# A change to a kernel

A Trainium2 kernel in raw Bass. Each change is traced through the code before it is run; then its result is given, and at the end why.

## The inputs

From the reference program:

~~~python
D_MODEL = 1024
BATCH = 1
SEQ = 512
DEPTH = 2
N_MIXERS = 2
N_LRU_LAYERS = (DEPTH + 1) // 2
N_FOX_LAYERS = DEPTH // 2
EPS = 1e-6
LRU_WIDTH = 1536
LRU_BLOCKS = 12
LRU_BLOCK_W = LRU_WIDTH // LRU_BLOCKS
CONV_WIDTH = 4
LRU_C = 8.0
FOX_HEADS = 16
FOX_HEAD_DIM = 64
FOX_WIDTH = FOX_HEADS * FOX_HEAD_DIM
Q_BLOCK = 128
NEG_INF = -1e30
D_CONV = D_MODEL
CONV_WIDTH_2 = 3
RET_HEADS = 4
RET_QK_DIM = 128
RET_V_DIM = 256
RET_QK = RET_HEADS * RET_QK_DIM
RET_V = RET_HEADS * RET_V_DIM
CHUNK = 128
ROPE_BASE = 10000.0
D_FF = 4 * D_MODEL
MAX_START = 1024
IN_SIZES = (D_CONV, D_CONV, D_CONV, RET_QK, RET_QK, RET_V, RET_V, D_MODEL, D_MODEL)
D_IN = 3 * D_CONV + 2 * RET_QK + 2 * RET_V + 2 * D_MODEL
_drawn_inputs = setup_inputs
def setup_inputs(seed=0):
    out = dict(first_inputs(seed))
    for name, value in second_inputs(seed + 1).items():
        if name != "x":
            out[name + "_2"] = value
    return out
def setup_inputs(seed=0):
    import zlib
    import numpy as np
    out = dict(_drawn_inputs(seed))
    spreads = {}
    factors = {'lru_ba': 8.0,
     'lru_bx': 8.0,
     'ret_norm_2': 7.135,
     'norm_final_2': 8.05,
     'norm_mlp_2': 3.457}
    for name, (base, spread) in spreads.items():
        noise = np.random.default_rng([zlib.crc32(name.encode()), seed]).standard_normal(out[name].shape)
        drawn = base * np.exp(spread * noise) if base else spread * noise
        out[name] = __import__('jax').numpy.asarray(drawn.astype(out[name].dtype))
    for name, factor in factors.items():
        out[name] = (out[name] * factor).astype(out[name].dtype)
    return out
~~~

## The kernel

This version passes the check below. Parts that the changes do not touch are left out, as marked.

~~~python
import math
from contextlib import ExitStack
import numpy as np
import concourse.bass as bass
from concourse import mybir
from concourse.alu_op_type import AluOpType as ALU
F32 = mybir.dt.float32
F32R = mybir.dt.float32r
BF16 = mybir.dt.bfloat16
I32 = mybir.dt.int32
ACT = mybir.ActivationFunctionType
AX_X = mybir.AxisListType.X
P = 128
SEQ = 512
D = 1024
DT = D // P
TT = SEQ // P
EPS = 1e-6
LRU_W = 1536
LT = LRU_W // P
# ... lines 21 to 23 left out
HD = 64
CONV2 = 3
# ... lines 26 to 32 left out
CB, CC, CU, CQ, CK, CV, CG, CGA, CGB = (int(v) for v in np.cumsum(
    [0, D, D, D, RH * RQK, RH * RQK, RH * RV, RH * RV, D]))
KT = 2
CW = KT * 512
# ... lines 37 to 40 left out
V_NG = 0
V_FG = V_NG + 2 * DT
# ... lines 43 to 47 left out
V_BF = V_AP + LT
V_LAYER = V_BF + 1
L_MIX, L_MLP, L_CW, L_RN = 0, DT, 2 * DT, 2 * DT + CONV2 * DT
L_COLS = L_RN + DT
V_NF = V_LAYER + LAYERS * L_COLS
V_COLS = V_NF + DT
# ... lines 54 to 71 left out
def two_pi_parts():
    parts, rest = [], 2 * math.pi
# ... lines 74 to 79 left out
    def __init__(self, kind, chunks=0, turns=0, incs=None, **args):
        self.kind, self.chunks, self.turns, self.args = kind, chunks, turns, args
        self.incs = incs or {}
class Bind:
    def __init__(self, name, value, body):
        self.name, self.value, self.body = name, value, body
SPLIT = {"a_hi": 4, "a_lo": 4}
INCS = {
# ... lines 88 to 115 left out
    "cu": {"vec": 4},
    "cb": {"vec": 16, **SPLIT},
    "ga": {"act_out": 4},
    "merge": {"vec": 4, **SPLIT},
    "up": {"act_out": 4, **SPLIT},
# ... lines 121 to 126 stand in the diff
    def s(kind, chunks=0, turns=0, stats=False, **args):
        incs = dict(INCS[kind])
        if stats:
            for k, v in STATS.items():
                incs[k] = incs.get(k, 0) + v
            if kind in TOKEN_COLUMNS:
                incs["vec"] += TT
        if "at" in args:
            incs = {"vec": 2, "a_hi": 2, "a_lo": 2}
        if "exps" in args:
            incs["act_out"] = incs.get("act_out", 0) + 4
        if args.get("apart"):
            incs = {"act_out": DT // 2, "vec": 2}
        if kind == "fox_gate" and args["part"] == "open":
            incs = {}
        if kind == "v" and args["to"] == "ret":
            incs = {"a_hi": TT}
        if args.get("rescale"):
# ... lines 145 to 155 stand in the diff
    def open_and_close(kind, *between, chunks=4, stats=False, **args):
        n = chunks // 2
        opening = s(kind, n, 0, part="open", **args)
        opening.incs = {}
        return [opening, *between, s(kind, n, 1, stats, part="close", **args)]
    def last_product(chunks, k, gain, **args):
        first, second = norm(gain)
# ... lines 163 to 165 left out
        at = {"b": n // 2, "half": n % 2}
# ... lines 167 to 180 left out
    for n, step in enumerate(lru):
# ... lines 182 to 192 left out
    def up():
# ... lines 194 to 200 left out
    v, g_, gb, turn = s("v", 4, 1, to="ret"), s("g", 4, 1), s("gb", 4, 1), s("ret_turn", 0, 1)
    def retention(**args):
# ... lines 203 to 211 stand in the diff
    def last_quarter(*work):
        return Bind("quarter", QUARTERS - 1, [*up(), *work])
    first = Bind("layer", 0, [*retention(rescale=True), *rest(),
                              last_quarter(*last_product(4, "y", "next", scaled=True))])
    last = Bind("layer", 1, [*retention(), *rest(),
# ... lines 217 to 220 left out
    for step, after in zip(working, working[1:]):
# ... lines 222 to 231 left out
class Chunks:
    def __init__(self, items):
# ... lines 234 to 245 left out
        for chunks, seven in steps + [(AHEAD, False)]:
# ... lines 247 to 251 left out
            first, done = len(self.raw_slot), len(self.operand)
# ... lines 253 to 273 left out
class Tally:
    def __init__(self):
        self.fixed = {k: 0 for k in COUNTED}
# ... lines 277 to 280 left out
    def value(self, name, plus=0, times=1):
        return times * self.fixed[name] + plus
    def var(self, name):
        return next(v for n, v in reversed(self.loops) if n == name)
    def walk(self, items, emit):
        for item in items:
            if isinstance(item, Step):
                before = dict(self.fixed)
# ... lines 289 to 296 left out
def build(nc, stream, xT, vecs, consts, positions, outT):
# ... lines 298 to 306 left out
    with ctx:
# ... lines 308 to 311 left out
        x = sb("x", [P, DT, SEQ], F32)
        h_both = sb("h_both", [P, 2, DT, SEQ], F32R)
# ... lines 314 to 319 stand in the diff
        w_lo = sb("w_lo", [P, RING, CW], F32R)
        arena_at = nc.sbuf_base
        arena = sb("arena", [P, A_WORDS], F32)
        rms = sb("rms", [P, SEQ], F32)
        rms_col = sb("rms_col", [P, TT], F32)
        sumsq = sb("sumsq", [P, SEQ], F32)
        vec_t = sb("vec_t", [P, V_COLS], F32)
# ... lines 327 to 337 left out
        bank = [ctx.enter_context(nc.psum_tensor(f"bank{i}", [P, SEQ], F32)) for i in range(8)]
        def area(at, *shape):
            n = int(np.prod(shape))
            assert at + n <= A_WORDS
            v = arena[:, at:at + n]
            if len(shape) == 2:
                v = v.rearrange("p (a b) -> p a b", a=shape[0])
            return v
        xc = area(0, LT, SEQ)
        u_pad = area(LT * SEQ, 4, SEQ + CONV1 - 1)
        at = LT * SEQ + 4 * (SEQ + CONV1 - 1)
# ... lines 349 to 354 left out
        def halves(row):
            return row.rearrange("p (a b) -> p a b", a=2)
# ... lines 357 to 380 left out
        z_pad = area(8192, 4, SEQ + CONV2 - 1)
        tmp2 = area(8192 + 4 * (SEQ + CONV2 - 1), 2, SEQ)
        decay = area(A_TAIL, RH, SEQ)
        cos_t, sin_t = area(A_TAIL + RH * SEQ, SEQ), area(A_TAIL + RH * SEQ + SEQ, SEQ)
        up_t = area(0, 4, SEQ)
# ... lines 386 to 394 stand in the diff
        raw_sum = area(10752, SEQ)
        fold_h, fold_sq, fold_eps = small[:, 0:DT], small[:, DT:2 * DT], small[:, 2 * DT:2 * DT + 1]
        fox_t = area(6144, 4, SEQ)
# ... lines 398 to 431 left out
        hi_ready = sem("hi_ready")
        lo_ready = sem("lo_ready")
        chunk_used = sem("chunk_used")
        bank_ready = sem("bank_ready")
        evacuated = sem("evacuated")
        a_hi = sem("a_hi")
        a_lo = sem("a_lo")
        act_out = sem("act_out")
        vec = sem("vec")
# ... lines 441 to 450 left out
        summed = sem("summed")
        mixed_hi = sem("mixed_hi")
        mixed_lo = sem("mixed_lo")
# ... lines 454 to 509 left out
        def _(pe):
# ... lines 511 to 532 left out
            def product(step, tile, ready=None, tokens_out=False):
                part = step.args.get("part")
                set_ = 4 * (T.fixed["turn"] % 2)
                k_at = KT * step.args.get("done", step.chunks if part == "close" else 0)
                for c in range(step.chunks):
# ... lines 538 to 554 left out
                    for kt in range(KT):
# ... lines 556 to 563 left out
                        first = k == 0
                        last = part != "open" and c == step.chunks - 1 and kt == KT - 1
                        for n in range(4):
# ... lines 567 to 585 left out
                            if last:
                                mm.then_inc(bank_ready, 1)
                    if c < step.chunks - 1 or part == "open":
                        mm.then_inc(chunk_used, 1)
# ... lines 590 to 592 left out
            def seven_products(step):
                set_ = begin_turn()
                sevens.add(T.fixed["turn"])
                first, lent, sum_, last = (bank[set_ + n] for n in range(4))
                early_t, late_t = slice(0, SEQ // 2), slice(SEQ // 2, SEQ)
# ... lines 598 to 604 stand in the diff
                        (sum_, of_quarter(1, late_t), False, 4, None))
                for place, (to, tile, fresh, seeds, mix) in enumerate(plan):
                    slot = (T.fixed["chunk"] + place) % RING
                    pe.wait_ge(lo_ready, T.value("chunk", place + 1))
                    if mix is not None:
                        pe.wait_ge(mixed_lo, T.mark["mix"] + mix + 1)
                    if seeds:
                        pe.wait_ge(seeded, T.value("seeds", seeds))
# ... lines 613 to 623 left out
                    if place < len(plan) - 1:
                        mm.then_inc(chunk_used, 1)
                    else:
                        mm.then_inc(bank_ready, 4)
            def mix(step):
                T.mark["mix"] = T.value("mixes")
            def up(step):
# ... lines 631 to 769 left out
                def value(pair, j):
                    for hh in (2 * pair, 2 * pair + 1):
                        rows = slice(HD * (hh % 2), HD * (hh % 2) + HD)
                        mm = pe.matmul(bank[7][rows, P * j:SEQ], v_tok[:, j, hh * HD:hh * HD + HD],
                                       probs_t(hh, j), start=j == 0, stop=j == TT - 1)
                    return mm
# ... lines 776 to 842 left out
            def whole_norm(step):
                pe.wait_ge(evacuated, T.value("turn", -4, 4))
                sums, spread = norm_banks(T)
# ... lines 846 to 857 left out
            def nothing(step):
                pass
# ... lines 860 to 863 left out
            kinds = {"prep": prep, "norm": norm, "x": of_h, "gates": gates, "lru_gate": of_h,
                     "residual": of_y, "forget": forget, "fq": of_h, "fk": of_h, "v": of_h,
                     "first_head": attention, "attention": attention, "last_turn": attention,
                     "last_head": attention, "fox_gate": fox_gate, "fold": nothing, "trig": nothing,
# ... lines 868 to 874 stand in the diff
            for n in range(AHEAD + bool(step.args.get("led")), AHEAD + step.chunks):
                yield n, (T.fixed["chunk"] + n) % RING
        def up_pair(n, t):
            return up_t[:, n:n + 2, t].rearrange("p n (a b) -> p n a b", a=2)
        def bank_pair(row):
            return row.rearrange("p (n b a) -> p n a b", n=2, a=2)
        def raw_of(T, n):
            place, raw, group = chunks.operand[T.fixed["chunk"] + n]
# ... lines 883 to 890 left out
        def _(act):
# ... lines 892 to 897 left out
            def round_raw(raw, made, slot, w):
# ... lines 899 to 902 left out
                A.activation(w_hi[:, slot, w], w_raw[:, chunks.raw_slot[raw], w], ACT.Copy).then_inc(hi_ready, 1)
            def split_ahead(step):
# ... lines 905 to 907 left out
                for n, slot in [next_slot(T)] if runs_ahead(step) else split_slots(T, step):
                    if n == RING - 1 and not opened:
                        wait(act, bank_ready, T.value("turn", 0, 4))
                    else:
                        act.wait_ge(chunk_used, T.value("used", n - RING + 1))
                    round_ahead(n, slot)
            owed = []
# ... lines 915 to 927 stand in the diff
                def ahead(n):
# ... lines 929 to 966 stand in the diff
                        act.wait_ge(vec, made + n + 1)
                        hi(n, up_t[:, n, :], slot + n)
                def first_squares():
                    for n in range(2):
                        act.wait_ge(evacuated, done)
                        A.activation(up_t[:, n, :], up_t[:, n, :], ACT.Square).then_inc(act_out, 1)
                def first_highs():
                    for n in range(2):
                        act.wait_ge(act_out, outs + n + 1)
                        hi(n, up_t[:, n, :], slot + n)
# ... lines 977 to 999 stand in the diff
                    return
                if T.fixed["turn"] > 0:
                    wait(act, evacuated, T.value("turn", -4 if late else 0, 4))
                for s, name in ((vec, "vec"), (a_lo, "a_lo"), (act_out, "act_out"), (a_hi, "a_hi")):
                    wait(act, s, T.value(name, -4 if step.kind == "conv" and name == "act_out" else 0))
            def banks(n, plus=0):
                act.wait_ge(bank_ready, T.value("turn", 4 * plus + n + 1, 4))
# ... lines 1007 to 1015 left out
            def hi(n, src, slot):
                A.activation(y_hi[:, slot, :], src, ACT.Copy).then_inc(a_hi, 1)
            def prep(step):
                act.dma_start(vec_t[:, :], vecs).then_inc(vecs_in, 16)
                act.wait_ge(consts_ready, MEMSETS)
                A.activation(small[:, 79:80], eps_t[:, :], ACT.Copy)
                act.wait_ge(vecs_in, 16)
            def rates(step):
                act.wait_ge(consts_ready, CONSTS)
# ... lines 1025 to 1030 stand in the diff
                return vec_t[:, g + k:g + k + 1]
            def norm(step):
# ... lines 1033 to 1035 left out
                if step.args["part"] == 1 and not isinstance(step.args["gain"], int):
# ... lines 1037 to 1039 left out
                    for i in range(DT // 2):
                        k = DT // 2 + i
                        A.activation(h_hi[:, k, :], x[:, k, :], ACT.Copy, scale=gain_column(step, k))\
                            .then_inc(a_hi, 1)
                    return
                for i in range(DT // 2):
                    k = step.args["part"] * DT // 2 + i
                    added(i)
                    A.activation(h_hi[:, k, :], x[:, k, :], ACT.Copy, scale=gain_column(step, k))\
                        .then_inc(a_hi, 1)
# ... lines 1050 to 1079 left out
            def added(i):
# ... lines 1081 to 1246 left out
            def g_step(step):
                in_place(lambda n: sg[:, n, :], ACT.Silu)
            def gb_step(step):
                half = T.var("half")
                in_place(lambda n: m_t[:, half * 4 + n, :], ACT.Sigmoid)
            def ret_proj(step):
# ... lines 1253 to 1272 left out
            def up(step):
                set_ = 4 * (T.fixed["turn"] % 2)
                for n in range(4):
                    banks(n)
                    A.activation(halves(up_t[:, n, :]), in_order(bank[set_ + n][:, :]), ACT.Relu).then_inc(evacuated, 1)
                read, outs, slot = T.value("turn", 0, 4), T.value("act_out"), 4 * step.args["j"]
                def squares_of_all():
                    for n in PART_ORDER:
                        act.wait_ge(evacuated, read + n + 1)
                        A.activation(up_t[:, n, :], up_t[:, n, :], ACT.Square).then_inc(act_out, 1)
                def highs_of_all():
# ... lines 1284 to 1290 stand in the diff
                set_ = 4 * (T.fixed["turn"] % 2)
                to, done = (v_tok, evacuated) if step.args["to"] == "fox" else (rv_hi, a_hi)
                for t in range(TT):
                    banks(t)
                    A.activation(to[:, t, :], bank[set_ + t][:, :], ACT.Copy, scale=rms_col[:, t:t + 1])\
                        .then_inc(done, 1)
# ... lines 1297 to 1325 left out
        def _(dve):
# ... lines 1327 to 1331 left out
            def remainder(n, slot):
                place, first, group = chunks.operand[T.fixed["chunk"] + n]
# ... lines 1334 to 1341 left out
                src = raw[{B21: 3, T3: 1, B22: 2}.get(place, 0)]
# ... lines 1343 to 1361 left out
            def banks(n, plus=0):
                dve.wait_ge(bank_ready, T.value("turn", 4 * plus + n + 1, 4))
            def got(n):
                dve.wait_ge(vec, T.value("vec", n))
            def read(n):
                dve.wait_ge(evacuated, T.value("turn", n + 1, 4))
            def acted(n):
                dve.wait_ge(act_out, T.value("act_out", n))
            def the_bank(n):
                return bank[4 * (T.fixed["turn"] % 2) + n]
            def product_bank(n):
                return in_order(the_bank(n)[:, :])
            def evacuate(tile):
                for n in range(4):
                    banks(n)
                    V.tensor_tensor(halves(tile(n)), product_bank(n), halves(rms[:, :]), ALU.mult).then_inc(evacuated, 1)
# ... lines 1378 to 1428 left out
            def rates(step):
# ... lines 1430 to 1451 left out
                link(V.scalar_tensor_tensor(out=c3, in0=c2, scalar=2.0, in1=c3, op0=ALU.mult, op1=ALU.add))
                link(V.tensor_scalar(rate[:, :], c3, LRU_C / 2, None, ALU.mult))
# ... lines 1454 to 1459 stand in the diff
                return vec_t[:, g + k:g + k + 1]
            def lo_of_h(k, i, gain):
                dve.wait_ge(a_hi, T.value("a_hi", i + 1))
                V.scalar_tensor_tensor(out=h_lo[:, k, :], in0=x[:, k, :], scalar=gain,
                                       in1=h_hi[:, k, :].bitcast(F32), op0=ALU.mult,
                                       op1=ALU.subtract).then_inc(a_lo, 1)
            def add_square(k, square, last):
                acted(square)
                if k == 0:
                    V.tensor_copy(sumsq[:, :], xsq[:, 0, :]).then_inc(vec, 1)
# ... lines 1470 to 1788 left out
            def ret_out(step):
                both = [(t, hh) for t in range(TT) for hh in range(2)]
# ... lines 1791 to 1795 left out
                diff, mean, var = small[:, 48:56], small[:, 56:64], small[:, 64:72]
# ... lines 1797 to 1827 left out
            def g_step(step):
                evacuate(lambda n: sg[:, n, :])
            def gb_step(step):
# ... lines 1831 to 1835 left out
            def ret_proj(step):
                half = T.var("half")
                for n in range(4):
                    banks(n)
                    m = halves(m_t[:, half * 4 + n, :])
                    V.tensor_tensor(m, product_bank(n), m, ALU.mult).then_inc(evacuated, 1)
                if step.args.get("rescale"):
# ... lines 1843 to 1864 stand in the diff
                    vb = 8 * pair
                    if pair:
                        dve.wait_ge(a_lo, T.value("a_lo", 2))
                    for tap in range(CONV2):
                        for q in range(2):
# ... lines 1870 to 1873 left out
                            if tap == 0:
                                V.tensor_scalar(tmp2[:, q, :], z, col, None, ALU.mult).then_inc(vec, 1)
# ... lines 1876 to 1879 left out
                    for q in range(2):
# ... lines 1881 to 1884 left out
                        V.tensor_tensor(z, product_bank(n), z, ALU.mult).then_inc(evacuated, 1)
                    for q in range(2):
                        read(2 * pair + q)
                        V.tensor_tensor(tmp2[:, q, :], tmp2[:, q, :], rms[:, :], ALU.mult).then_inc(vec, 1)
                    for q in range(2):
                        n = 2 * pair + q
                        dve.wait_ge(a_hi, T.value("a_hi", n + 1))
                        V.tensor_tensor(y_lo[:, half * 4 + n, :], tmp2[:, q, :],
                                        y_hi[:, half * 4 + n, :].bitcast(F32), ALU.subtract).then_inc(a_lo, 1)
            def merge(step):
                j = step.args["j"]
                for n in range(4):
                    banks(n)
                    g = halves(ga_t[:, 4 * j + n, :])
                    V.tensor_tensor(g, product_bank(n), g, ALU.mult).then_inc(evacuated, 1)
                for n in range(4):
                    read(n)
# ... lines 1902 to 1964 stand in the diff
                                           op0=ALU.max, op1=ALU.mult).then_inc(vec, 1)
                def last_lows():
# ... lines 1967 to 1971 left out
                if step.args["paired"]:
                    ahead(10)
                    owed.extend((last_lows, first_lows))
                else:
# ... lines 1976 to 1985 stand in the diff
                    for i, n in enumerate(PART_ORDER):
# ... lines 1987 to 1993 stand in the diff
                     "residual": residual, "forget": forget, "log_sig": log_sig, "cumulate": cumulate, "fq": fq_step,
                     "fk": fk_step,
                     "first_head": attention, "attention": attention, "last_turn": attention,
                     "last_head": attention, "fox_gate": fox_gate, "fold": fold, "trig": trig,
# ... lines 1998 to 2004 stand in the diff
                    seven(step)
                    return
                closing = step.args.get("part") == "close" and step.kind in ("x", "lru_gate", "residual")
# ... lines 2008 to 2017 left out
def order_of_weights(lru_w_in, lru_wa, lru_wx, lru_w_out, fox_w_in, fox_w_out, w_in, w_conv_out,
                     w_ret_out, w_o, w_up, w_down):
    def group(w, columns, rows=None):
        w = w[rows] if rows is not None else w
        cols = np.concatenate([w[:, a:a + n] for a, n in columns], axis=1)
        return cols.reshape(-1, KT, P, 512).transpose(0, 2, 1, 3).reshape(-1, P, CW)
    def stored_by_halves(chunks):
        return chunks.reshape(-1, P, KT, 256, 2).transpose(0, 1, 2, 4, 3).reshape(-1, P, CW)
    def quarters(w):
        w = w.reshape(2, DT // 2, P, 2, 2 * P)
        return np.stack([w[k, :, :, n].transpose(1, 0, 2).reshape(P, CW) for k, n in ((0, 0), (0, 1), (1, 1), (1, 0))])
    out = []
    for step, args in flat(schedule()):
        kind = step.kind
        b = args.get("b", 0)
        half = args.get("half", 0)
        layer = args.get("layer", 0)
# ... lines 2035 to 2040 left out
        elif kind == "gates":
            blocks = slice(4 * b + 2 * half, 4 * b + 2 * half + 2)
            both = np.concatenate([lru_wa[blocks], lru_wx[blocks]])
# ... lines 2044 to 2062 left out
        elif kind in ("fq", "fk", "fox_gate") or (kind == "v" and "layer" not in args):
            at = {"fq": 0, "fk": D, "v": 2 * D, "fox_gate": 3 * D}[kind]
            out.append(group(fox_w_in, [(at + 512 * half, 512)], rows))
            if kind == "v":
                out[-1] = stored_by_halves(out[-1])
# ... lines 2068 to 2075 stand in the diff
            out.append(group(w_ret_out[layer], [(512 * half, 512)]))
        elif kind == "merge":
            out.append(group(w_conv_out[layer], [(512 * j, 512)]))
        elif kind == "up":
# ... lines 2080 to 2085 left out
    half = RQK // 2
# ... lines 2087 to 2125 left out
    args = [nc.dram_tensor(f"in_{k}", v.shape, mybir.dt.from_np(v.dtype), kind="ExternalInput").ap()
            for k, v in arrays.items()]
# ... lines 2128 to 2131 left out
~~~

## The check

Each version is built for the chip and then run in the instruction-level simulator with its race detector on. The run must end, and the outputs must be finite and agree with the reference within bounds. A version can fail by a data race, a semaphore race, a deadlock, NaN or inf, wrong values, a read of memory that it has not written, or a refusal by the build. The simulator fills memory that was never written with NaN and refuses most reads of bytes that still belong to an earlier tile.

## Change 1, to the kernel above

~~~diff
--- before.py
+++ after.py
@@ -121,6 +121,7 @@
     "mix": {"act_out": DT // 2, "sums": 12, "mixes": 2},
     "final": {"act_out": 1, "vec": 1},
 }
+SEVEN_INCS = {"up": {"vec": 4, "act_out": 2}, "cc": {"vec": 3}, "cu": {"vec": 8}}
 STATS = {"stats": 1, "sumsq_read": 1, "vec": 1}
 TOKEN_COLUMNS = ("forget", "qk")
 def schedule():
@@ -145,11 +146,13 @@
             incs["vec"] = incs.get("vec", 0) + 1 + DT
         if args.get("seven"):
             chunks = len(SEVEN)
-            incs = {**incs, "vec": 4, "act_out": 2, "seeds": 4}
+            incs = {**incs, **SEVEN_INCS[kind], "seeds": 4}
         if args.get("scaled"):
             incs["vec"] = incs.get("vec", 0) + 4
+        if kind == "mix" and args.get("rest"):
+            incs = {**incs, "sums": 16, "vec": 2}
         if args.get("mixing"):
-            incs = {**incs, "sums": 4, "mixes": 2}
+            incs = {**incs, "sums": 4 if kind == "up" else 0, "mixes": 2}
         return Step(kind, chunks, turns, incs, stats=stats, **args)
     def norm(gain):
         return [s("norm", gain=gain, part=0), s("norm", gain=gain, part=1)]
@@ -203,9 +206,12 @@
         return [s("enter"), Bind("half", 0, [s("qk", 4, 1, True), v, *scores, g_, *outs]),
                 Bind("half", 1, [v]), Bind("half", 0, [turn]), Bind("half", 1, [s("qk", 4, 1), g_, *scores]),
                 Bind("half", 0, [gb]), Bind("half", 1, [*outs, gb, turn]),
-                Bind("half", 0, [s("ret_proj", 4, 1, **args)]), Bind("half", 1, [s("ret_proj", 4, 1)])]
+                Bind("half", 0, [s("mix", rest=True), s("ret_proj", 4, 1, led=True, **args)]), Bind("half", 1, [s("ret_proj", 4, 1)])]
     def rest():
-        return [*(Bind("half", n, [s("cc", 4, 1), s("cu", 4, 1), s("cb", 4, 1), s("ga", 4, 1)]) for n in range(2)),
+        def both(**args):
+            return [s("cc", 0, 1, seven=True, **args), s("cu", 0, 1, seven=True)]
+        return [Bind("half", 0, [*both(mixing=True), s("ga", 4, 1), s("cb", 4, 1)]),
+                Bind("half", 1, [*both(), s("cb", 4, 1), s("ga", 4, 1)]),
                 s("merge", 4, 1, j=0), s("merge", 4, 1, j=1), *last_product(4, "m", "mlp"),
                 Bind("quarter", 0, [*first_up(), *down(True)]),
                 *(Bind("quarter", n, [*up(), *down()]) for n in range(1, QUARTERS - 1))]
@@ -314,6 +320,7 @@
         h_hi, h_lo = h_both[:, 0], h_both[:, 1]
         y_hi_at = nc.sbuf_base
         y_hi = sb("y_hi", [P, LT, SEQ], F32R)
+        y_lo_at = nc.sbuf_base
         y_lo = sb("y_lo", [P, LT, SEQ], F32R)
         w_raw = sb("w_raw", [P, RING, CW], F32)
         w_hi = sb("w_hi", [P, RING, CW], F32R)
@@ -386,9 +393,32 @@
         mixed_raw = area(MIX_AT + 4 * CW, 4, CW)
         mixed = nc.alloc_sbuf_tensor_at("mixed", [P, 2, 4, DT // 2, SEQ // 2], F32R, offset=arena_at + 4 * MIX_AT)
         early = area(MIX_AT + 8 * CW, DT // 2, SEQ // 2)
+        y_lo_raw = nc.alloc_sbuf_tensor_at("y_lo_raw", [P, LT * SEQ], F32, offset=y_lo_at)
+        def in_rest(step):
+            return step.args.get("rest") or step.kind in ("cc", "cu")
+        def mixed_at(n):
+            return {0: 8, 1: 10, 2: 4, 3: 6}[n]
+        def mixed_part(step, part, n):
+            if not in_rest(step):
+                return mixed[:, part, n]
+            return (y_hi, y_lo)[part][:, mixed_at(n):mixed_at(n) + 2, :].rearrange("p a (c t) -> p (a c) t", c=2)
+        def mixed_sum(step, n):
+            if not in_rest(step):
+                return mixed_raw[:, n, :]
+            if n < 2:
+                return y_lo_raw[:, mixed_at(n) * SEQ:(mixed_at(n) + 2) * SEQ]
+            return area(8192 if n == 2 else 5120, CW)
+        def early_of(step):
+            return area(4096, DT // 2, SEQ // 2) if in_rest(step) else early
+        kept_rest = area(6144, 4, SEQ)
+        squared_rms = sumsq[:, :]
+        def z_pair(n, t):
+            return z_pad[:, n:n + 2, CONV2 - 1 + t.start:CONV2 - 1 + t.stop].rearrange("p n (a b) -> p n a b", a=2)
+        def tmp_pair(q):
+            return tmp2[:, q, :].rearrange("p (n a b) -> p n a b", n=2, a=2)
         kept_t = nc.alloc_sbuf_tensor_at("kept_t", [P, 4, SEQ], F32, offset=y_hi_at + 4 * DT * SEQ)
-        def kept(T, n):
-            return kept_t[:, 2 * (T.fixed["turn"] % 2) + n, :]
+        def kept(T, step, n):
+            return (kept_rest if in_rest(step) else kept_t)[:, 2 * (T.fixed["turn"] % 2) + n, :]
         xsq = area(0, 2, SEQ)
         raw_sq = area(8704, 2, SEQ)
         last_sq = area(0, DT // 2, SEQ)
@@ -598,7 +628,7 @@
                 def of_quarter(k_half, t):
                     return lambda part, k: h_both[:, part, 4 * k_half + k, t]
                 def of_mixed(n):
-                    return lambda part, k: mixed[:, part, n, k, :]
+                    return lambda part, k: mixed_part(step, part, n)[:, k, :]
                 plan = ((first, of_quarter(0, early_t), True, 0, None), (lent, of_mixed(0), True, 0, 0),
                         (sum_, of_mixed(1), False, 1, 1), (first, of_quarter(1, early_t), False, 1, None),
                         (sum_, of_mixed(2), False, 3, 2), (last, of_mixed(3), False, 3, 3),
@@ -868,7 +898,7 @@
                      "log_sig": nothing, "cumulate": nothing, "rates": nothing, "enter": enter, "gate_mul": gate_mul, "conv": conv,
                      "taps": nothing, "input_gate": nothing, "scan": nothing, "squares": nothing,
                      "qk": of_h, "ret_scores": ret_scores, "ret_out": ret_out, "ret_turn": ret_turn,
-                     "g": of_h, "gb": of_h, "ret_proj": of_y, "cc": of_h, "cu": of_h, "cb": of_h,
+                     "g": of_h, "gb": of_h, "ret_proj": of_y, "cc": seven_products, "cu": seven_products, "cb": of_h,
                      "ga": of_h, "merge": of_y, "up": up, "mix": mix, "final": whole_norm}
             T.walk(steps, lambda step: kinds[step.kind](step))
         def split_slots(T, step):
@@ -915,13 +945,11 @@
             def pay(count=None):
                 for _ in range(len(owed) if count is None else min(count, len(owed))):
                     owed.pop(0)()
-            def nothing():
-                pass
             def seven(step):
                 part_before[0] = None
                 set_ = 4 * (T.fixed["turn"] % 2)
                 first, lent, sum_, last = (bank[set_ + n][:, :] for n in range(4))
-                slot = 4 * step.args["j"]
+                slot = 4 * step.args.get("j", 0)
                 before, done = T.value("turn", 0, 4), T.value("turn", 4, 4)
                 def products(n):
                     act.wait_ge(chunk_used, T.value("used", n))
@@ -929,38 +957,69 @@
                     round_ahead(n, (T.fixed["chunk"] + n) % RING)
                 def keep(out, src):
                     A.activation(out, src, ACT.Copy).then_inc(seeded, 1)
-                def positive(src, t):
-                    return A.activation(up_pair(0, t), bank_pair(src), ACT.Relu)
+                def mixed_highs():
+                    for n in (2, 3):
+                        mixed_high(step, n, T.value("sums", step.incs["sums"]))
+                def tiles_out(src, t):
+                    if step.kind == "up":
+                        return A.activation(up_pair(0, t), bank_pair(src), ACT.Relu)
+                    return A.activation(z_pair(0, t), bank_pair(src), ACT.Copy)
+                def first_out():
+                    if step.kind == "cu":
+                        return
+                    act.wait_ge(a_lo, T.value("a_lo"))
+                    act.wait_ge(evacuated, before)
+                    if step.kind == "cc":
+                        act.wait_ge(vec, T.value("vec"))
+                    tiles_out(first, slice(0, SEQ // 2)).then_inc(evacuated, 1)
                 if not step.args.get("led"):
                     act.wait_ge(bank_ready, before)
                     ahead(3)
                 products(1)
                 keep(sum_, first)
-                pay(2)
-                ahead(4)
-                products(2)
-                keep(kept(T, 0), lent)
-                pay(1)
-                if step.args.get("mixing"):
-                    mixed_high(2, T.value("sums", 4))
-                    mixed_high(3, T.value("sums"))
-                products(3)
-                keep(last, sum_)
-                ahead(5)
-                pay(1)
-                ahead(6)
-                products(4)
-                act.wait_ge(a_lo, T.value("a_lo"))
-                act.wait_ge(evacuated, before)
-                positive(first, slice(0, SEQ // 2)).then_inc(evacuated, 1)
-                ahead(7)
-                products(5)
-                keep(kept(T, 1), sum_)
+                if step.kind == "up" and step.args.get("mixing"):
+                    ahead(4)
+                    products(2)
+                    keep(kept(T, step, 0), lent)
+                    mixed_highs()
+                    products(3)
+                    keep(last, sum_)
+                    ahead(5)
+                    pay(1)
+                    ahead(6)
+                    products(4)
+                    ahead(7)
+                    products(5)
+                    keep(kept(T, step, 1), sum_)
+                    pay(1)
+                    first_out()
+                else:
+                    pay(2)
+                    ahead(4)
+                    products(2)
+                    keep(kept(T, step, 0), lent)
+                    pay(1)
+                    if step.args.get("mixing"):
+                        mixed_highs()
+                    products(3)
+                    keep(last, sum_)
+                    ahead(5)
+                    pay(1)
+                    ahead(6)
+                    products(4)
+                    if not step.args.get("mixing"):
+                        first_out()
+                    ahead(7)
+                    products(5)
+                    keep(kept(T, step, 1), sum_)
+                    if step.args.get("mixing"):
+                        first_out()
                 ahead(8)
                 products(6)
                 ahead(9)
-                act.wait_ge(bank_ready, done)
-                positive(sum_, slice(SEQ // 2, SEQ)).then_inc(evacuated, 3)
+                if step.kind != "cu":
+                    act.wait_ge(bank_ready, done)
+                    tiles_out(sum_, slice(SEQ // 2, SEQ)).then_inc(evacuated, 3)
                 outs, made, next_slot_ = T.value("act_out"), T.value("vec"), (T.fixed["chunk"] + 10) % RING
                 def last_highs():
                     for n in (2, 3):
@@ -977,23 +1036,24 @@
                 raw, combined_at = raw_of(T, 10)
                 def next_chunk():
                     round_raw(raw, combined_at, next_slot_, slice(0, CW))
+                rest = (last_highs, first_squares, first_highs) if step.kind == "up" else ()
                 if step.args["paired"]:
-                    owed.extend((next_chunk, last_highs, first_squares, first_highs))
+                    owed.extend((next_chunk, *rest))
                 else:
-                    last_highs()
-                    next_chunk()
-                    first_squares()
-                    first_highs()
-            def mixed_high(n, sums):
+                    for part in (*rest[:1], next_chunk, *rest[1:]):
+                        part()
+            def mixed_high(step, n, sums):
                 act.wait_ge(summed, sums)
-                A.activation(mixed[:, 0, n], mixed_raw[:, n, :].rearrange("p (a b) -> p a b", a=DT // 2),
+                A.activation(mixed_part(step, 0, n), mixed_sum(step, n).rearrange("p (a b) -> p a b", a=DT // 2),
                              ACT.Copy).then_inc(mixed_hi, 1)
             def mix(step):
+                if in_rest(step):
+                    act.wait_ge(vec, T.value("vec", 1))
                 for k in range(DT // 2):
-                    A.activation(early[:, k, :], x[:, k, SEQ // 2:SEQ], ACT.Copy,
+                    A.activation(early_of(step)[:, k, :], x[:, k, SEQ // 2:SEQ], ACT.Copy,
                                  scale=gain_column(step, k)).then_inc(act_out, 1)
                 for n in range(2):
-                    mixed_high(n, T.value("sums", 4 * n + 4))
+                    mixed_high(step, n, T.value("sums", 4 * n + 4))
             def join(step):
                 late = step.args.get("beside") or step.kind in ("taps", "norm", "squares", "fold", "final")
                 if T.fixed["turn"] == 0 and step.kind == "norm":
@@ -1025,6 +1085,8 @@
                 act.wait_ge(rates_v, 1)
                 A.activation(small[:, 0:LT], small[:, 0:LT], ACT.Exp, scale=-1.0).then_inc(rates_a, 1)
             def gain_column(step, k):
+                if step.args.get("rest"):
+                    return fold_h[:, k:k + 1]
                 g = step.args.get("gain", "mlp")
                 if not isinstance(g, int):
                     g = V_LAYER + {"next": L_COLS + L_MIX, "mlp": L_MLP}[g] + T.var("layer") * L_COLS
@@ -1284,7 +1346,7 @@
                     for i, n in enumerate(PART_ORDER):
                         act.wait_ge(act_out, outs + i + 1)
                         hi(n, up_t[:, n, :], slot + n)
-                owed.extend((squares_of_all, nothing, nothing, highs_of_all))
+                owed.extend((squares_of_all, highs_of_all))
                 if not step.args.get("owing"):
                     pay()
             def v_step(step):
@@ -1454,6 +1516,8 @@
                 link(V.tensor_scalar(rate_m2[:, :], c3, -LRU_C, None, ALU.mult))
                 assert count[0] == RATES_V, count
             def gain_column(step, k):
+                if step.args.get("rest"):
+                    return fold_h[:, k:k + 1]
                 g = step.args.get("gain", "mlp")
                 if not isinstance(g, int):
                     g = V_LAYER + {"next": L_COLS + L_MIX, "mlp": L_MLP}[g] + T.var("layer") * L_COLS
@@ -1843,22 +1907,10 @@
                     dve.wait_ge(raw_sum_read, 1)
                     V.reciprocal(raw_sum, raw_sum).then_inc(vec, 1)
                     got(1)
+                    dve.wait_ge(summed, T.value("sums"))
                     for k in range(DT):
                         V.scalar_tensor_tensor(out=x[:, k, :], in0=x[:, k, :], scalar=vec_t[:, V_FG + k:V_FG + k + 1],
                                                in1=raw_sum, op0=ALU.mult, op1=ALU.mult).then_inc(vec, 1)
-            def cc_step(step):
-                V.memset(z_pad[:, :, 0:CONV2 - 1], 0.0).then_inc(vec, 1)
-                evacuate(lambda n: z_pad[:, n, CONV2 - 1:])
-            def cu_step(step):
-                for n in range(4):
-                    banks(n)
-                    if n >= 2:
-                        got(n - 1)
-                    V.tensor_tensor(halves(tmp2[:, n % 2, :]), product_bank(n), halves(rms[:, :]), ALU.mult)\
-                        .then_inc(evacuated, 1)
-                    read(n)
-                    z = z_pad[:, n, CONV2 - 1:]
-                    V.tensor_tensor(z, z, tmp2[:, n % 2, :], ALU.mult).then_inc(vec, 1)
             def cb_step(step):
                 half = T.var("half")
                 for pair in range(2):
@@ -1902,63 +1954,114 @@
                     g = ga_t[:, 4 * j + n, :]
                     V.tensor_tensor(g, g, m_t[:, 4 * j + n, :], ALU.add).then_inc(vec, 1)
                 split_lo(lambda n: ga_t[:, 4 * j + n, :], lambda n: 8 + n if j == 0 else n)
+            def mixed_k(step, n, k):
+                return mixed_sum(step, n)[:, SEQ // 2 * k:SEQ // 2 * (k + 1)]
             def sums_of(n, step):
                 after = {0: 0, 1: 4, 2: 0, 3: 8}[n]
                 for k in range(DT // 2):
                     far, op = {0: (4, ALU.add), 1: (0, ALU.subtract), 2: (0, ALU.subtract), 3: (4, ALU.add)}[n]
                     t = slice(SEQ // 2, SEQ) if n == 0 else slice(0, SEQ // 2)
-                    added = early[:, k, :] if n in (0, 2) else mixed_k({1: 0, 3: 1}[n], k)
+                    added = early_of(step)[:, k, :] if n in (0, 2) else mixed_k(step, {1: 0, 3: 1}[n], k)
                     if n == 0:
                         acted(k + 1)
                     elif after:
                         dve.wait_ge(summed, T.value("sums", after - 4 + k + 1))
-                    V.scalar_tensor_tensor(out=mixed_k(n, k), in0=x[:, far + k, t], scalar=gain_column(step, far + k),
+                    V.scalar_tensor_tensor(out=mixed_k(step, n, k), in0=x[:, far + k, t], scalar=gain_column(step, far + k),
                                            in1=added, op0=ALU.mult, op1=op).then_inc(summed, 1)
-            def mixed_low(n, sums, highs):
+            def mixed_low(step, n, sums, highs):
                 dve.wait_ge(summed, sums)
                 dve.wait_ge(mixed_hi, highs)
-                V.tensor_tensor(mixed[:, 1, n], mixed_raw[:, n, :].rearrange("p (a b) -> p a b", a=DT // 2),
-                                mixed[:, 0, n].bitcast(F32), ALU.subtract).then_inc(mixed_lo, 1)
+                V.tensor_tensor(mixed_part(step, 1, n), mixed_sum(step, n).rearrange("p (a b) -> p a b", a=DT // 2),
+                                mixed_part(step, 0, n).bitcast(F32), ALU.subtract).then_inc(mixed_lo, 1)
             def mix(step):
                 split_ahead(step)
-                for n in (0, 1, 3):
+                if in_rest(step):
+                    gain = vec_t[:, V_LAYER + T.var("layer") * L_COLS + L_MIX:][:, 0:DT]
+                    if T.var("layer") == 0:
+                        V.tensor_tensor(fold_h, vec_t[:, V_FG:V_FG + DT], gain, ALU.mult).then_inc(vec, 1)
+                    else:
+                        V.tensor_copy(fold_h, gain).then_inc(vec, 1)
+                    V.tensor_tensor(squared_rms, rms[:, :], rms[:, :], ALU.mult).then_inc(vec, 1)
+                    got(1)
+                for n in (0, 1, 3, 2) if in_rest(step) else (0, 1, 3):
                     sums_of(n, step)
                 for n in range(2):
-                    mixed_low(n, T.value("sums", 12), T.value("mixes", n + 1))
+                    mixed_low(step, n, T.value("sums", step.incs["sums"]), T.value("mixes", n + 1))
             owed = []
             def pay(count=None):
                 for _ in range(len(owed) if count is None else min(count, len(owed))):
                     owed.pop(0)()
             def seven(step):
-                last = bank_pair(the_bank(3)[:, :])
-                kept_lent, kept_sum = (bank_pair(kept(T, n)) for n in range(2))
-                slot, highs = 4 * step.args["j"], T.value("a_hi")
+                first, sum_, last = (bank_pair(the_bank(n)[:, :]) for n in (0, 2, 3))
+                kept_lent, kept_sum = (bank_pair(kept(T, step, n)) for n in range(2))
+                early_t, late_t = slice(0, SEQ // 2), slice(SEQ // 2, SEQ)
+                slot, highs = 4 * step.args.get("j", 0), T.value("a_hi")
+                kind, mixing = step.kind, step.args.get("mixing")
                 def ahead(n):
                     remainder(n, (T.fixed["chunk"] + n) % RING)
                 def low(n, count):
                     dve.wait_ge(a_hi, highs + count)
                     V.tensor_tensor(y_lo[:, slot + n, :], up_t[:, n, :], y_hi[:, slot + n, :].bitcast(F32),
                                     ALU.subtract).then_inc(a_lo, 1)
-                if step.args.get("mixing"):
+                def mixed_lows():
+                    for n in (2, 3):
+                        mixed_low(step, n, T.value("sums", step.incs["sums"]), T.value("mixes", n - 1))
+                def times(z, out, count):
+                    got(count)
+                    V.tensor_tensor(z, out, z, ALU.mult).then_inc(vec, 1)
+                if kind == "up" and mixing:
                     sums_of(2, step)
                 if not step.args.get("led"):
                     ahead(3)
-                pay(1)
-                ahead(4)
-                if step.args.get("mixing"):
-                    for n in (2, 3):
-                        mixed_low(n, T.value("sums", 4), T.value("mixes", n - 1))
-                ahead(5)
-                pay(1)
-                for n in range(6, 9):
-                    ahead(n)
+                if kind == "up" and mixing:
+                    ahead(4)
+                    mixed_lows()
+                    for n in (5, 6, 7):
+                        ahead(n)
+                    pay(1)
+                else:
+                    pay(1)
+                    ahead(4)
+                    if mixing:
+                        mixed_lows()
+                    ahead(5)
+                    pay(1)
+                    ahead(6)
+                    ahead(7)
+                ahead(8)
                 dve.wait_ge(a_lo, T.value("a_lo"))
                 dve.wait_ge(evacuated, T.value("turn", 0, 4))
+                dve.wait_ge(vec, T.value("vec"))
+                if kind == "cc":
+                    if mixing:
+                        dve.wait_ge(mixed_lo, T.value("mixes", 2))
+                    V.memset(z_pad[:, :, 0:CONV2 - 1], 0.0).then_inc(vec, 1)
+                if kind == "cu":
+                    dve.wait_ge(chunk_used, T.value("used", 4))
+                    V.tensor_tensor(z_pair(0, early_t), first, z_pair(0, early_t), ALU.mult).then_inc(evacuated, 1)
+                out = {"up": lambda t: up_pair(2, t), "cc": lambda t: z_pair(2, t),
+                       "cu": lambda t: tmp_pair(0 if t == late_t else 1)}[kind]
                 dve.wait_ge(seeded, T.value("seeds", 4))
-                V.tensor_tensor(up_pair(2, slice(SEQ // 2, SEQ)), kept_sum, kept_lent, ALU.add).then_inc(vec, 1)
+                V.tensor_tensor(out(late_t), kept_sum, kept_lent, ALU.add).then_inc(vec, 1)
+                if kind == "cu":
+                    times(z_pair(2, late_t), out(late_t), 1)
                 ahead(9)
                 dve.wait_ge(chunk_used, T.value("used", 6))
-                V.tensor_tensor(up_pair(2, slice(0, SEQ // 2)), last, kept_lent, ALU.add).then_inc(vec, 1)
+                V.tensor_tensor(out(early_t), last, kept_lent, ALU.add).then_inc(vec, 1)
+                if kind == "cc":
+                    ahead(10)
+                    return
+                if kind == "cu":
+                    times(z_pair(2, early_t), out(early_t), 3)
+                    ahead(10)
+                    dve.wait_ge(bank_ready, T.value("turn", 4, 4))
+                    V.tensor_tensor(z_pair(0, late_t), sum_, z_pair(0, late_t), ALU.mult).then_inc(evacuated, 3)
+                    got(4)
+                    dve.wait_ge(evacuated, T.value("turn", 4, 4))
+                    for n in range(4):
+                        z = z_pad[:, n, CONV2 - 1:]
+                        V.tensor_tensor(z, z, squared_rms, ALU.mult).then_inc(vec, 1)
+                    return
                 got(2)
                 for n in range(2, 4):
                     V.scalar_tensor_tensor(out=up_t[:, n, :], in0=up_t[:, n, :], scalar=0.0, in1=up_t[:, n, :],
@@ -1976,10 +2079,6 @@
                     last_lows()
                     ahead(10)
                     first_lows()
-            def mixed_k(n, k):
-                return mixed_raw[:, n, SEQ // 2 * k:SEQ // 2 * (k + 1)]
-            def nothing():
-                pass
             def up(step):
                 highs, slot = T.value("a_hi"), 4 * step.args["j"]
                 def lows_of_all():
@@ -1987,7 +2086,7 @@
                         dve.wait_ge(a_hi, highs + i + 1)
                         V.tensor_tensor(y_lo[:, slot + n, :], up_t[:, n, :], y_hi[:, slot + n, :].bitcast(F32),
                                         ALU.subtract).then_inc(a_lo, 1)
-                owed.extend((nothing, lows_of_all))
+                owed.append(lows_of_all)
                 if not step.args.get("owing"):
                     pay()
             kinds = {"prep": prep, "norm": norm, "x": x_step, "lru_gate": lru_gate,
@@ -1998,7 +2097,7 @@
                      "rates": rates, "gate_mul": gate_mul, "conv": conv, "input_gate": input_gate,
                      "scan": scan, "squares": squares,
                      "qk": qk_step, "ret_scores": ret_scores, "ret_out": ret_out, "ret_turn": ret_turn, "v": v_step,
-                     "g": g_step, "gb": gb_step, "ret_proj": ret_proj, "cc": cc_step, "cu": cu_step,
+                     "g": g_step, "gb": gb_step, "ret_proj": ret_proj,
                      "cb": cb_step, "ga": ga_step, "merge": merge, "up": up, "mix": mix, "final": final}
             def emit(step):
                 if step.args.get("seven"):
@@ -2068,8 +2167,8 @@
         elif kind == "qk":
             out.append(group(w_in[layer], [(CQ + 256 * half, 256), (CK + 256 * half, 256)]))
         elif kind in ("v", "g", "gb", "cc", "cu", "cb", "ga"):
-            at = {"v": CV, "g": CG, "gb": CGB, "cc": CC, "cu": CU, "cb": CB, "ga": CGA}[kind]
-            out.append(group(w_in[layer], [(at + 512 * half, 512)]))
+            at = {"v": CV, "g": CG, "gb": CGB, "cc": CC, "cu": CU, "cb": CB, "ga": CGA}[kind] + 512 * half
+            out.append(quarters(w_in[layer][:, at:at + 512]) if args.get("seven") else group(w_in[layer], [(at, 512)]))
             if kind == "v":
                 out[-1] = stored_by_halves(out[-1])
         elif kind == "ret_proj":
~~~

### Trace

1. Hunks in order.
 - `SEVEN_INCS` gives `up` vec 4/act_out 2, `cc` vec 3, `cu` vec 8. `mix` with `rest` has sums 16 and vec 2. `mixing` on `cc` adds sums 0, mixes 2.
 - Schedule: `mix(rest)` before `ret_proj` half 0 with `led=True`; `cc` and `cu` become seven-product steps; half 0 runs `ga` then `cb`, half 1 `cb` then `ga`.
 - Buffers: `y_lo_raw`, mixed parts in y_hi/y_lo slots 4..11, sums 2 and 3 in arena 8192 and 5120, early at 4096, `kept_rest` at 6144, `squared_rms` in `sumsq`.
 - PE: `of_mixed` through `mixed_part`; `cc`, `cu` dispatch.
 - ACT: `seven` reordered, z outputs, `mix` waits on vec, `owed` loses its `nothing` entries.
 - DVE: `gain_column`, rescale wait on `summed`, `mix`, `seven`, removal of `cc_step` and `cu_step`.
 - Host: `quarters` for seven steps.

2. Semaphore totals, `cc`. DVE vec: memset 1, late add 1, early add 1 = 3, equal to `SEVEN_INCS`. Evacuated: ACT 1 + 3 = 4, one turn. Seeded: `sum_`, kept 0, `last`, kept 1 = 4. INCS for `cc` is left out, so other keys cannot be seen.
 `cu`: late add 1, times 2, early add 3, times 4, then four squared products = 8. Evacuated: DVE 1 + 3 = 4. Both agree.

3. `mix` totals. DVE: `fold_h` 1 and `squared_rms` 1 = 2. `sums_of` over 0, 1, 3, 2 gives 16. `after` waits: n=1 waits sums 0+k+1, the k-th of group 0; n=3 waits 4+k+1, the k-th of group 1. Group 2 needs only early. Act_out 4, mixes: ACT highs 0 and 1 here, 2 and 3 in `cc`. `mixed_high(n, 4n+4)` waits 4 then 8, matching groups 0 and 1. Closes.

4. Sums base in the mixing `cc`. `T.value("sums", step.incs["sums"])` with incs 0 is the current total, all 16 from `mix`. For `up` it is 4 more. DVE `mixed_low` for 2 and 3 waits `mixes` n-1: 1 and 2. At `cc` the base counts the two of `mix`, so `mixed_hi` 3 and 4. Correct. PE's mark is taken in `mix`: `T.mark["mix"] + mix + 1`, 1..4, right.

5. Does mixed storage survive ret_proj and the place of y? ret_proj is `of_y`; y slots used are 8 k-tiles. `mixed_at`: parts 0..3 at 8-9, 10-11, 4-5, 6-7. Raw sums 0 and 1 sit in y_lo 8..11, free for an 8-tile product if it reads 0..7. Low parts 0 and 1 overwrite `y_lo` 8..11, the raw sums themselves: `mixed_low(0)` reads `y_lo_raw` and writes the same elements in place, after waiting `summed` 16, so sum 1 and sum 3, which read raw 0 and 1, are done, and after mixed_hi n+1, so ACT has read it. In-place same index is sound. Parts 2 and 3 go to slots 4..7, written in `cc` by ACT's `mixed_high` after `products(2)`, which waits for cc's second chunk; PE runs in order, so ret_proj's matmuls of slots 4..7 have finished.

6. Arena: sum 3 at 5120..6143, sum 2 at 8192..9215, early 4096..5119, `kept_rest` 6144..8191. z_pad is at 8192 with 4·514 = 2056 words to 10247; tmp2 10248..11271; raw_sum 10752..11263. Is sum 2 read before z_pad is written in `cc`? DVE's memset waits `mixed_lo` 2 more; `mixed_lo` total 4 comes from DVE's own lows. `T.value("mixes", 2)` = base (2) + 2 = 4. ACT's write of z waits only `a_lo`, `evacuated`, `vec`. In the mixing case `first_out()` comes after `products(5)`: chunk 5 in the plan is (sum_, mixed 2)'s, so PE waited `mixed_lo` mark+3. The plan order: place 4 is mixed(2), place 5 mixed(3). `products(5)` waits five used, so place 4 done, hence low 2 done. Sum 2 is free when ACT writes z_pad rows 0 and 1 (8192..). Closed. DVE's z rows 2 and 3 are its own later writes.

7. ACT z write against the memset: columns 0..1 against 2..; disjoint. For half 1, z_pad's previous readers are `cb`'s taps on DVE, with vec waited in `first_out` (`T.value("vec")`), and all `a_lo`. `ga` writes follow. For half 1 ACT waits vec base at `cc`. Closed.

8. `cu` first product on DVE: reads z rows 0,1 early, written by ACT in `cc` with evacuated 1. `dve.wait_ge(evacuated, turn 0)` at `cu` covers cc's four. It waits `vec` base, covering the DVE's z rows 2,3. It reads bank `first` after `used 4`: place 3 is the last write of `first`, so four used. PSUM bank `first` is not written in places 4..6. ACT concurrently reads `first` in `keep(sum_, first)` after products(1). Does DVE's read overlap it? ACT's keep must finish, since PE's place 2 waits `seeded` 1. Closed.
 Bank `last`: ACT seeds it (3), PE place 5 adds, DVE reads after used 6. Bank `lent`: no DVE read.
 Bank `sum_` late: DVE waits bank_ready of 4; kept 1 was read by ACT with `seeded` 4, required before place 6 (`seeds` 4). Closed.

9. `kept_rest` indexes 2·(turn%2)+n, rows 0..3 at 6144..8191. cc and cu use opposite parities. Next half's `cc` writes kept rows of its parity, last read by DVE two or more turns earlier. Half 0's cc at turn t, then cu t+1, ga, cb, cc t+4: same parity; DVE readers waited? ACT passed evacuated waits of later steps. ret_out, sg or m_t placement in the arena is in unseen lines (349-380).

10. tmp2 in `cu`: late in row 0, early in row 1. Prior tmp2 readers: `cb` subtracts with a_lo, waited through `a_lo` base. Each row holds 512 elements = 2 tiles × 256; `tmp_pair` is p n=2, a, b=2: 512/4 = 128. z_pair slice is 256 wide → a=128,b=2. Match with `bank_pair` "p (n b a)" n=2, a=2: that rearrange fixes a=2 and gives b=128, placing "p n b a". `up_pair` uses "(a b) -> a b" b-last 2 from 256, so shape n,128,2. Same shape.

11. Squared rms: z = cc·cu raw, multiplied by rms² once; the old form multiplied each by rms. Equal. `squared_rms` lives in `sumsq`. Is sumsq rewritten before `cu` of half 1? ga, cb, merge follow; norms come later with `last_product`. In the last step rms and its stats are read before. With layer 0 `rescale`, x is changed by V_FG·raw_sum in ret_proj, after `mix` read x. For layer 0 the h in use was rounded from x times fold_h = FG·gain, in line with x before rescale. The ACT early reads of x precede the rescale: the sums wait `acted(4)`, and the added `summed` wait covers DVE's own.

12. `fold_h` rewriting: `small[:, 0:8]` was used earlier by the fold and by other retention code; diff/mean/var sit at 48..71. ACT `mix` waits vec 1 before reading, and DVE `got(1)` waits before sums. Previous ACT readers of `fold_h`: the `fold` steps and, for layer 1, layer 0's `mix`, long done.

13. `ret_proj led=True`: `mix` now performs `split_ahead` on DVE, and `led` skips the first chunk in `split_slots` (`AHEAD + bool(led)`). ACT's side: emission of its split_ahead for `mix` depends on `runs_ahead` in unseen lines; `mix` as used before `up` has the same pairing. `up` was `led` in the mlp path. ret_proj is a plain step with 4 chunks, and `range(AHEAD+1, AHEAD+4)` gives three; `mix` supplies one. But is the ACT early write in 4096..5119 free of retention tiles? The gb `ret_turn` of half 1 precedes; areas left out.

14. ACT at `mix`: early writes wait vec base+1, which DVE posts in its `mix` after its earlier work. Is DVE's previous `a_lo` work (ret_turn) done reading arena 4096..? DVE issue order is not completion order by itself, but the `vec` increment follows DVE's instructions; `join` on ACT waits evacuated, vec, a_lo, act_out and a_hi base values. Closed where `join` is called. DVE's writes of sum 3 in 5120.. and sum 2 in 8192.. need ACT's and PE's old reads finished: DVE waits `acted` first, and PE's reads of y and retention tiles feed ret_turn's results. y_lo 8..11 raw writes: prior PE readers there are retention or fox, ordered by the same chain.

15. ACT pay order: `owed` after `up` loses two `nothing`s on ACT and one on DVE. In mixing `up`, ACT pays 1 then 1: in mixing `up` after `ahead(5)` squares, then highs after `keep`; DVE pays `lows` once after `ahead(7)`. DVE `ahead(7)` needs ACT's `round_ahead(7)`, issued after the highs? ACT: `ahead(7)` precedes the second pay. No cycle: DVE ahead(7) waits ACT ahead(7), which waits used 4. Place 3 needs seeded 3 only. `keep(kept 1)` needs products(5), needing lo of place 4. Then highs, then DVE lows, then `ahead(8)`. ACT's `first_out` waits `a_lo` base, given by DVE lows after ahead(7). Closed.
 In non-mixing ups, `owed` of four or none on ACT: ACT pay(2), pay(1), pay(1); DVE pay(1), pay(1). In `cc` non-mixing, `cc` has no `rest` but owes `next_chunk` if paired; the first `pay(2)` takes it; DVE runs ahead(10) directly. ACT `first_out` before ahead(7), DVE's memset after ahead(8): no dependency back.

16. Forecast. The totals, banks, mixed storage and removed waits close on printed lines. The riskiest new access is ACT's write of z_pad over raw sum 2 in the mixing `cc`, closed by `products(5)` behind the `mixed_lo` wait of place 4. The residue is arena placement in unseen lines. A pass is expected.

Verdict before the run: it passes the check (chance of passing: 69 in 100).

### Result

The version failed with a data race.

~~~text
RaceCondition: Single-core race (core 0)
WRITE(w_hi) without proper synchronization with prior op READ(w_hi) which is PE instruction #3888, but this WRITE is only synchronized with PE instructions through #3886.
Prior Instruction I-5470 :  PE Matmult out=[dt.float32@bank2_set:[[512, 128], [1, 256]]] in=[dt.float32r@h_both_set+6400:[[8192, 128], [1, 128], [128, 2]], dt.float32r@w_hi_set:[[4096, 128], [1, 128]]] start_tensor_calc=False stop_tensor_calc=False tile_size=(128, 128) tile_position=(0, 0) 
Current Instruction I-15846 : ACT Activation wait:S[raw_loaded0]>=544 out=[dt.float32r@w_hi_set:[[4096, 128], [1, 1024]]] in=[dt.float32@w_raw_set:[[4096, 128], [1, 1024]], 0, 1, 0] func=ActivationFunctionType.Copy  update:S[hi_ready]++1
~~~

## Trying a fix

The message sets PE matmul #3888, a read of `w_hi` into `bank2`, against an ACT copy over all 1024 columns of a slot; that copy is ordered only behind #3886. In `h_both`, 6400 = 4096 + 4·512 + 256: low part, tile 4, late half, so the matmul belongs to place 6, `of_quarter(1, late_t)`. The full-width copy fits `next_chunk`, which fills slot `(chunk + 10) % RING`; the waits before each `ahead` imply a likely RING of 4, so that is place 6's slot. `products(6)` covers places 0 to 5 only. Formerly `act.wait_ge(bank_ready, done)` always followed; the change put it under `if step.kind != "cu":`, so `cu` rounds the chunk early. The repair must restore that wait for every kind, before both the immediate and the owed copy. DVE's `ahead(10)` likely follows `hi_ready`, so it needs no other wait.

~~~diff
--- before.py
+++ after.py
@@ -1018,6 +1018,6 @@
                 products(6)
                 ahead(9)
+                act.wait_ge(bank_ready, done)
                 if step.kind != "cu":
-                    act.wait_ge(bank_ready, done)
                     tiles_out(sum_, slice(SEQ // 2, SEQ)).then_inc(evacuated, 3)
                 outs, made, next_slot_ = T.value("act_out"), T.value("vec"), (T.fixed["chunk"] + 10) % RING
~~~

Place 6 raises `bank_ready` by 4 on its last matmul, so the restored wait orders every read of its weight slot before the copy. No count changes. It cannot close a cycle: place 6 needs `seeded` and chunk 9, and ACT has issued both, while DVE reaches `ahead(9)` without chunk 10. `cc` and `up` keep their order. What remains is a hidden second fault, most likely in arena placement or a wait on unprinted lines. Chance of passing: 77 in 100.

The patched version passed the check.

The pass confirms that the wait before `next_chunk` was what was missing: the patch orders the copy in `cu` behind place 6 and changes nothing else. `cc` and `up` already had the wait, so no other place needs it. The likely RING of 4 is certain: the message's stride of 4096 for `w_hi` is RING times 1024. That `ahead(10)` follows `hi_ready` was a guess at left-out lines; the patched version was not run on a chip. The try misnamed what place 6 needs: it waits for `lo_ready` at `T.value("chunk", place + 1)`, which is its own chunk 6, and chunk 9 belongs to a later step. ACT issues chunk 6 and all four seeds before the restored wait, so there is still no cycle. The try also asked for the wait before the owed copy. Where the next step is a seven-product step, `pay` comes after its `products(1)`, and that wait already covers place 6 of the step before. The immediate copy is the one that needed the restored wait.

## Why change 1 failed

A ring slot is free once the last product that reads it has ended. Place 6 posts no `chunk_used`, only `mm.then_inc(bank_ready, 4)`, and the Trainium skill's TensorE page states that matmuls complete in program order, so that count covers the place. Before the change the evacuation's wait also guarded the slot. A chip is exposed too: the skill's architecture overview calls unsynchronised access to shared memory by parallel engines a real hazard.

The trace in hindsight. No step checked the wait before `next_chunk` in `cu`. Step 2 took `SEVEN_INCS` totals as agreement, and step 15 followed `next_chunk` for `cc` alone: "`cc` has no `rest` but owes `next_chunk` if paired". Neither asked what frees chunk 10's slot. The hunk shows it: `act.wait_ge(bank_ready, done)` goes under the `cu` test, while `next_chunk` stays outside it.

Step 16's "removed waits close on printed lines" was therefore false, since this wait was removed for `cu`.

Step 10's shapes were wrong: `bank_pair` gives "p n a b" with a=2 and b=128, as do `up_pair`, `z_pair` and `tmp_pair`; they still match. Step 15's "Place 3 needs seeded 3 only" was wrong too: the plan gives place 3 a seed count of 1, and 3 belongs to places 4 and 5. Its finding of no cycle there is not affected.

To carry over. When a wait that guarded both an evacuation and a ring slot's reuse moves under a condition for the evacuation, check the slot write that still runs when the condition is false. Count which products the remaining semaphore covers, the last one included.
